# A change to a kernel

A Trainium2 kernel in raw Bass. Each change is traced through the code before it is run; then its result is given, and at the end why.

## The inputs

From the reference program:

~~~python
D_MODEL = 1024
BATCH = 1
SEQ = 256
DEPTH = 2
N_A_LAYERS = DEPTH // 2
N_B_LAYERS = DEPTH - N_A_LAYERS
HEAD_DIM = 64
N_HEADS = D_MODEL // HEAD_DIM
DECAY_LORA = 64
AAA_LORA = 64
GATE_LORA = 160
N_SHIFT_MIX = 6
GN_EPS = 64e-5
RMS_EPS = 1e-6
SB_BLOCK = 128
N_GROUPS = 4
EXPERTS_PER_GROUP = 4
N_EXPERTS = N_GROUPS * EXPERTS_PER_GROUP
TOP_K_INNER = 2
D_EXPERT = 256
kernel_name = "yoco_rwkv7_stickbreak_hmoe"
_drawn_inputs = setup_inputs
def setup_inputs(seed: int = 0) -> dict:
    key = jax.random.key(seed)
    ks = iter(jax.random.split(key, 48))
    C, H, N = D_MODEL, N_HEADS, HEAD_DIM
    nA, nB = N_A_LAYERS, N_B_LAYERS
    G, E, NE, F = N_GROUPS, EXPERTS_PER_GROUP, N_EXPERTS, D_EXPERT
    def nrm(shape, scale):
        return jax.random.normal(next(ks), shape, jnp.float32) * scale
    def unif(shape, lo, hi):
        return jax.random.uniform(next(ks), shape, jnp.float32, lo, hi)
    return {
        "x": nrm((BATCH, SEQ, C), 1.0),
        "norm_mix": 1.0 + nrm((DEPTH, C), 0.02),
        "norm_ffn": 1.0 + nrm((DEPTH, C), 0.02),
        "norm_kv": 1.0 + nrm((C,), 0.02),
        "norm_final": 1.0 + nrm((C,), 0.02),
        "rw_mix": unif((nA, N_SHIFT_MIX, C), 0.0, 1.0),
        "rw_w_rkv": nrm((nA, 3, C, C), C ** -0.5),
        "rw_w0": unif((nA, C), -5.0, -1.0),
        "rw_w1": nrm((nA, C, DECAY_LORA), C ** -0.5),
        "rw_w2": nrm((nA, DECAY_LORA, C), 0.1 * DECAY_LORA ** -0.5),
        "rw_a0": nrm((nA, C), 0.1),
        "rw_a1": nrm((nA, C, AAA_LORA), C ** -0.5),
        "rw_a2": nrm((nA, AAA_LORA, C), 0.1 * AAA_LORA ** -0.5),
        "rw_g1": nrm((nA, C, GATE_LORA), C ** -0.5),
        "rw_g2": nrm((nA, GATE_LORA, C), GATE_LORA ** -0.5),
        "rw_k_k": 0.85 + nrm((nA, C), 0.05),
        "rw_k_a": 1.0 + nrm((nA, C), 0.05),
        "rw_r_k": nrm((nA, H, N), 0.1),
        "rw_lnx_w": 1.0 + nrm((nA, C), 0.02),
        "rw_lnx_b": nrm((nA, C), 0.02),
        "rw_w_out": nrm((nA, C, C), C ** -0.5),
        "w_kv": nrm((C, 2 * C), C ** -0.5),
        "sb_w_q": nrm((nB, C, C), C ** -0.5),
        "sb_w_out": nrm((nB, C, C), C ** -0.5),
        "moe_w_group": nrm((DEPTH, C, G), C ** -0.5),
        "moe_b_group": nrm((DEPTH, G), 0.01),
        "moe_w_inner": nrm((DEPTH, C, G, E), C ** -0.5),
        "moe_b_inner": nrm((DEPTH, G, E), 0.01),
        "moe_w_gate": nrm((DEPTH, NE, C, F), C ** -0.5),
        "moe_w_up": nrm((DEPTH, NE, C, F), C ** -0.5),
        "moe_w_down": nrm((DEPTH, NE, F, C), F ** -0.5),
    }
def setup_inputs(seed=0):
    import zlib
    import numpy as np
    out = dict(_drawn_inputs(seed))
    spreads = {}
    factors = {'norm_kv': 3.517,
     'norm_final': 8.281,
     'rw_w1': 6.683,
     'rw_w2': 6.596,
     'rw_lnx_w': 2.965,
     'rw_lnx_b': 2.845,
     'moe_b_group': 3.046,
     'moe_b_inner': 7.629}
    for name, (base, spread) in spreads.items():
        noise = np.random.default_rng([zlib.crc32(name.encode()), seed]).standard_normal(out[name].shape)
        drawn = base * np.exp(spread * noise) if base else spread * noise
        out[name] = __import__('jax').numpy.asarray(drawn.astype(out[name].dtype))
    for name, factor in factors.items():
        out[name] = (out[name] * factor).astype(out[name].dtype)
    return out
~~~

## The kernel

This version passes the check below. Parts that the changes do not touch are left out, as marked.

~~~python
import concourse.bass as bass
from concourse import mybir
from contextlib import ExitStack
PHASES = ["rwkv", "moe0", "attn", "moe1"]
def trunk_program(nc, x, norm_mix, norm_ffn, norm_kv, norm_final,
                  rw_mix, rw_w_rkv, rw_w0, rw_w1, rw_w2, rw_a0, rw_a1, rw_a2, rw_g1, rw_g2,
                  rw_k_k, rw_k_a, rw_r_k, rw_lnx_w, rw_lnx_b, rw_w_out,
                  w_kv, sb_w_q, sb_w_out,
                  moe_w_group, moe_b_group, moe_w_inner, moe_b_inner,
                  moe_w_gate, moe_w_up, moe_w_down, out):
    f32, f32r = mybir.dt.float32, mybir.dt.float32r
    ALU, ACT, AX = mybir.AluOpType, mybir.ActivationFunctionType, mybir.AxisListType
    P = 128
# ... lines 14 to 25 left out
    HD = rw_r_k.shape[2]
    CH = 64
# ... lines 28 to 32 left out
    def load_dense(sp, dst, w, n, g, sem):
        v = w[g * HALF:(g + 1) * HALF, n * HALF:(n + 1) * HALF].rearrange("(b p) c -> p b c", p=P)
        for a in range(2):
            sp.dma_start(dst[:, 2 * a:2 * a + 2, :], v[:, 2 * a:2 * a + 2, :]).then_inc(sem, 16)
# ... lines 37 to 69 left out
    def load_no(kind, p, half=0):
        return LOADS.index((kind, p, half))
# ... lines 72 to 75 left out
    with ctx:
# ... lines 77 to 82 left out
        def place(name, shape, dt=f32, at=None):
            size = 4
            for s in shape[1:]:
                size *= s
            size = (size + 31) // 32 * 32
            if at is None:
                at = cursor[0]
                cursor[0] += size
            assert at + size <= SIZE, (name, at, size)
            return nc.alloc_sbuf_tensor_at(name, shape, dt, offset=ARENA + at)
        KB = 1024
# ... lines 94 to 123 left out
        xa_lo = place("xa_lo", [P, NC, T], f32r, at=XA_AT + 8 * KB)
        xb_hi = place("xb_hi", [P, NC, T], f32r, at=XA_AT + 16 * KB)
        xb_lo = place("xb_lo", [P, NC, T], f32r, at=XA_AT + 24 * KB)
        xt_hi = place("xt_hi", [P, NT, C], f32r, at=XA_AT + 16 * KB)
        xt_lo = place("xt_lo", [P, NT, C], f32r, at=XA_AT + 24 * KB)
        xs = place("xs", [P, NT, C], at=XA_AT + 32 * KB)
        prow = place("prow", [n_rows, P], at=XA_AT + 40 * KB)
        M0 = XA_AT + 40 * KB
# ... lines 132 to 157 left out
        token_int = place("token_int", [P, NT], mybir.dt.int32, at=off[0] + KB)
# ... lines 159 to 165 left out
        r_cmp = place("r_cmp", [P, NT * NR // EG, EG, 2 * EG], at=xe_at + KB)
# ... lines 167 to 169 left out
        r_t2 = place("r_t2", [P, NT, E], at=off[0] + KB // 2)
# ... lines 171 to 174 left out
        y_hi = [mplace("y_hi0", [P, 2, HALF], f32r), place("y_hi1", [P, 2, HALF], f32r, at=XA_AT + 32 * KB)]
        y_lo = [mplace("y_lo0", [P, 2, HALF], f32r), place("y_lo1", [P, 2, HALF], f32r, at=XA_AT + 36 * KB)]
        silu_g = place("silu_g", [P, NT, F], at=y_at)
        hact = place("hact", [P, NT, F], at=y_at + 2 * KB)
        hT = [place(f"hT{c}", [P, NF, T], at=y_at + (4 + 2 * c) * KB) for c in range(2)]
        assert off[0] <= R0 + 80 * KB
        def load_buf(i, at):
            return [place(f"load{i}_{c}", [P, 4, HALF], at=a) for c, a in enumerate(at)]
        load_bufs = [load_buf(0, (R0 + 80 * KB, R0 + 96 * KB)), load_buf(1, (R0 + 88 * KB, R0 + 104 * KB)),
                     load_buf(2, (R0, R0 + 8 * KB)), w_ring[0:2], w_ring[2:4],
                     load_buf(5, (32 * KB, 40 * KB)), load_buf(6, (48 * KB, 56 * KB))]
# ... lines 186 to 189 left out
        rstd_diag = place("rstd_diag", [P, NT, P], at=XA_AT + 32 * KB)
        rstd_row = place("rstd_row", [P, T], at=XA_AT + 33 * KB)
# ... lines 192 to 199 left out
        def rplace(name, shape, kb, dt=f32):
            return place(name, shape, dt, at=R0 + int(kb * KB))
# ... lines 202 to 224 left out
        ka_row = place("ka_row", [P, C], at=h_at + 4 * KB)
        off[0] = R0 + 108 * KB
        to_t = mplace("to_t", [P, P])
        before_t = mplace("before_t", [P, P])
        LEVELS = 6
        mask_t = mplace("mask_t", [P, P])
        level = [mplace(f"level{i}", [P, CH]) for i in range(LEVELS)]
        before_c = mplace("before_c", [P, CH])
        to_c = mplace("to_c", [P, CH])
        ident_c = mplace("ident_c", [P, CH])
        in_chunk = mplace("in_chunk", [P, 2])
        chunk_decay = mplace("chunk_decay", [P, NC, T // CH])
# ... lines 237 to 243 left out
        S = [None] + [rplace(f"state{c}", [P, 4, HD], 80 + c) for c in range(1, 4)]
        MT = [None] + [rplace(f"step_t{c}", [P, 4, HD], 83 + c) for c in range(1, 3)]
        QT = [None] + [rplace(f"out_t{c}", [P, 4, CH], kb) for c, kb in ((1, 86), (2, 87), (3, 80))]
        U = rplace("u_rows", [P, NT, HH, HD], 88)
        AT = rplace("AT", [P, 4, T], 0)
        BT = rplace("BT", [P, 4, T], 4)
        KT = rplace("KT", [P, 4, T], 8)
        RT = rplace("RT", [P, 4, T], 12)
        lnw_row = rplace("lnw_row", [P, C], 16)
        lnb_row = rplace("lnb_row", [P, C], 20)
        vb = rplace("vb", [P, HALF], 24)
        y_sq = rplace("y_sq", [P, NT, HALF], 26)
        y_m = rplace("y_m", [P, NT, 4, HH], 30)
        def chunked(name, kb):
            return [place(f"{name}{par}", [P, 8, CH], at=int((kb + 2 * par) * KB)) for par in range(2)]
        ArkT = chunked("ark_t", 24)
        ArbT = chunked("arb_t", 28)
# ... lines 261 to 266 stand in the diff
        PS = ctx.enter_context(nc.psum_tensor("ps", [P, 8, HALF], f32))
        ZT_BANK = (0, 2, 0, 2)
        x_loaded = sem("x_loaded")
        params_loaded = sem("params_loaded")
        router_loaded = sem("router_loaded")
        w_loaded = [sem(f"w_loaded{i}") for i in range(RING)]
        hi_ready = sem("hi_ready")
        lo_ready = sem("lo_ready")
        load_in = [sem(f"load_in{i}") for i in range(BUFS)]
        load_used = sem("load_used")
        y_half = sem("y_half")
# ... lines 278 to 307 left out
        for ph in PHASES:
            h_done[ph] = h_added
            if ph.startswith("moe"):
                k = int(ph[3])
                packed_sems[k] = {q: sem(f"packed{k}_{q}") for q in
                                  ("pick", "x_psum", "first_x_turns", "x_out", "slot_gates", "gates_out", "y_hi", "y_lo", "combined", "added")}
                norms[ph] = Norm(prev, [], halves=2, rows=False)
            if ph == "rwkv":
                norms[ph] = Norm(prev, [])
                rw = {q: sem(f"rw_{q}") for q in
                      ("hn_act", "lora_loaded", "rows_loaded", "late_loaded", "x_again",
# ... lines 319 to 322 left out
                       "p_psum", "xt_psum", "x_out", "xt_out", "xf_psum", "xf_out", "u_psum", "u_out",
# ... lines 324 to 341 left out
        def _(sp):
# ... lines 343 to 354 left out
            def dense(n):
                slot_free(n)
                w, half, g = dense_pieces[n]
                load_dense(sp, w_ring[n % RING], w, half, g, w_loaded[n % RING])
            def moe_loads(k):
# ... lines 360 to 369 left out
                for i, (kind, p, half) in enumerate(LOADS):
# ... lines 371 to 378 left out
                    for c in range(2):
                        dst, e = load_bufs[q][c], 2 * p + c
                        if kind == "in":
                            for a, w in ((0, moe_w_gate), (1, moe_w_up)):
                                rows = w[k, e, half * HALF:(half + 1) * HALF, :]
                                sp.dma_start(dst[:, 2 * a:2 * a + 2, :],
                                             rows.rearrange("(p q i) f -> p q (i f)", p=P, q=2)
                                             ).then_inc(load_in[q], 16)
                        else:
                            src = moe_w_down[k, e].rearrange("(f p) c -> p f c", p=P)
                            for f in range(NF):
                                sp.dma_start(dst[:, 2 * f:2 * f + 2, :].rearrange("p a c -> p (a c)"), src[:, f, :]
# ... lines 391 to 434 left out
        def _(pool):
# ... lines 436 to 485 left out
            def rwkv_masks():
# ... lines 487 to 489 left out
                link(sel(out=before_t[:, :], in_=causal[:, :], compare_op=ALU.is_ge, fill=0.0, base=0,
                         pattern=[[-CH, P // CH], [0, CH]], channel_multiplier=1))
                link(sel(out=to_t[:, :], in_=to_t[:, :], compare_op=ALU.is_ge, fill=0.0, base=0,
                         pattern=[[-CH, P // CH], [0, CH]], channel_multiplier=1))
                link(sel(out=in_chunk[:, 0:1], in_=ones[:, 0:1], compare_op=ALU.is_ge, fill=0.0, base=CH - 1,
                         pattern=[[0, 1]], channel_multiplier=-1))
                link(sel(out=in_chunk[:, 1:2], in_=ones[:, 0:1], compare_op=ALU.is_ge, fill=0.0, base=-CH,
                         pattern=[[0, 1]], channel_multiplier=1))
                def fold(dst, mask):
                    return nc.gpsimd.tensor_tensor(dst[:, :], mask[:, 0:CH], mask[:, CH:P], ALU.add)
# ... lines 500 to 502 left out
                link(nc.gpsimd.tensor_tensor(add_tiles[:, :], ident_c[:, 0:LT], ident_c[:, LT:CH], ALU.add))
                for i in range(LEVELS):
# ... lines 505 to 517 left out
                    if i < LEVELS - 1:
# ... lines 519 to 521 left out
            def rwkv_phase():
                for a in range(2):
                    c = slice(a * HALF, (a + 1) * HALF)
# ... lines 525 to 536 left out
                def to_mask(a):
                    for n, dst in enumerate((ArbT[0], ArbT[1], ArkT[0], ArkT[1])):
                        pool.wait_ge(rw["raw"], 4 * a + n + 1)
                        nc.gpsimd.tensor_tensor(dst[:, :, :], dst[:, :, :],
                                                to_c[:, :].unsqueeze(1).broadcast_to([P, 8, CH]), ALU.mult
                                                ).then_inc(rw["masked"], 1)
                def bonus_rows(a, j):
# ... lines 544 to 549 left out
                    c = slice(a * HALF, (a + 1) * HALF)
# ... lines 551 to 587 left out
        def _(act):
            def split_hi(n):
# ... lines 590 to 594 left out
                nc.scalar.activation(whi[n % HI][:, :, :], w_ring[n % RING][:, :, :], ACT.Copy).then_inc(hi_ready, 1)
# ... lines 596 to 607 left out
            def norm(nm):
                act.preload_act_table(ACT.Sqrt)
                for i, (col, hi, lo) in enumerate(nm.gains):
                    for bank in range(NC // 2):
# ... lines 612 to 615 left out
                        for b in (2 * bank, 2 * bank + 1):
                            m = nc.scalar.activation(hi[:, b, :], PS[:, 4 + bank, (b % 2) * T:(b % 2 + 1) * T],
                                                     ACT.Copy, scale=cols[:, col + b:col + b + 1])
# ... lines 619 to 629 left out
            def moe_phase(k):
# ... lines 631 to 637 left out
                def row_hi(j, a):
                    nc.scalar.activation(in_rows(xt_hi[:, j, :], a), by_row(h[:, j, :], a), ACT.Copy
                                         ).then_inc(s["xt_hi"], 1)
                def turned(i):
                    act.wait_ge(*nm.at("turned", i + 1))
                    nc.scalar.activation(xT[:, 2 * i:2 * i + 2, :].rearrange("p b t -> p (b t)"), PS[:, 4 + i, :],
                                         ACT.Copy).then_inc(s["xT_act"], 1)
# ... lines 645 to 655 left out
                nc.scalar.activation(lgT[:, :], PS[:, 0, 0:T], ACT.Copy).then_inc(s["lgT"], 1)
# ... lines 657 to 675 left out
            def packed_experts(k):
                s = packed_sems[k]
                def channels(q, a):
# ... lines 679 to 681 left out
                    for i in range(4):
                        b = 4 * a + i
                        m = nc.scalar.activation(xe[q % 2][:, b, :], PS[:, 2 + i // 2, i % 2 * T:(i % 2 + 1) * T],
                                                 ACT.Copy, scale=row_gains[:, k, b:b + 1])
# ... lines 686 to 693 left out
                def turned(p):
                    act.wait_ge(*ex(k, "hT_psum", 2 * p + 2))
                    nc.scalar.activation(hs[:, :, :].rearrange("p f t -> p (f t)"), PS[:, 5, 0:NF * P], ACT.Copy
                                         ).then_inc(expert_sems["hs"], 2)
                def y_part(p):
# ... lines 699 to 701 left out
                    nc.scalar.activation(y_hi[p % 2][:, :, :], PS[:, 0:2, :], ACT.Copy).then_inc(s["y_hi"], 2)
# ... lines 703 to 716 left out
                for a in range(2):
                    act.wait_ge(*((load_used, (k + 1) * NL) if a else (y_half, k + 1)))
                    nc.scalar.activation(y_hi[(NP - 1) % 2][:, a, :], PS[:, a, :], ACT.Copy).then_inc(s["y_hi"], 1)
            def all_experts(k):
                s = packed_sems[k]
                act.wait_ge(s["x_psum"], 3)
                for i in range(2):
                    nc.scalar.activation(xT[:, 4 * i:4 * i + 4, :].rearrange("p (n b) t -> p n (b t)", n=2),
                                         PS[:, 4 + 2 * i:6 + 2 * i, :], ACT.Copy).then_inc(s["x_out"], 1)
                gate_exps(k)
                for p in range(NP):
# ... lines 728 to 734 left out
                    for c in range(2):
                        act.wait_ge(*ex(k, "hT_psum", 2 * p + c + 1))
                        nc.scalar.activation(hT[c][:, :, :].rearrange("p f t -> p (f t)"), PS[:, 4 + 2 * c, :],
                                             ACT.Copy).then_inc(expert_sems["hs"], 1)
                for r in range(HI):
                    next_dense(k, r)
            def rwkv_phase():
# ... lines 742 to 745 left out
                for bank in range(4):
                    act.wait_ge(*nm.at("turned", bank + 1))
                    for b in (2 * bank, 2 * bank + 1):
                        m = nc.scalar.activation(hnT[:, b, :], PS[:, 4 + bank, (b % 2) * T:(b % 2 + 1) * T],
                                                 ACT.Copy, scale=cols[:, b:b + 1])
                    m.then_inc(rw["hn_act"], 1)
                def key_hi(q):
                    act.wait_ge(rw["mixed"], q + 1)
                    nc.scalar.activation(xa_hi[:, 2 * q:2 * q + 2, :], mixed_[0][:, 2 * q:2 * q + 2, :], ACT.Copy
                                         ).then_inc(rw["x_hi"], 1)
                def x_hi(i, dst, n, halves=(0, 1)):
                    act.wait_ge(rw["mixed"], i + 4)
                    for g in halves:
                        nc.scalar.activation(dst[:, 4 * g:4 * g + 4, :], mixed_[i][:, 4 * g:4 * g + 4, :], ACT.Copy
                                             ).then_inc(rw["x_hi"], 1)
                def out(dst, n, bank0, name, piece):
                    act.wait_ge(piece_used, piece + 1)
                    nc.scalar.activation(dst[:, :, n * HALF:(n + 1) * HALF], PS[:, bank0:bank0 + 2, :], ACT.Copy
# ... lines 764 to 777 left out
                nc.scalar.activation(za[0:LW, :], PS[0:LW, 5, 0:T], ACT.Copy).then_inc(rw["z"], 1)
# ... lines 779 to 782 left out
                for i, (dst, name) in enumerate(((sig, "sig"), (a_s, "a"))):
                    act.wait_ge(rw["lora2"], i + 1)
                    for j in range(NT):
                        nc.scalar.activation(dst[:, j, :].rearrange("p (a c) -> p a c", a=2),
# ... lines 787 to 805 left out
                def decays(a):
                    act.wait_ge(rw["cum"], a + 1)
                    for i, (dst, bank, sc) in enumerate(((e0, 4, -LOG_DECAY), (e1, 4, LOG_DECAY), (e0, 6, -LOG_DECAY))):
# ... lines 809 to 812 left out
                        nc.scalar.activation(dst[:, :, :], PS[:, bank:bank + 2, :], ACT.Exp, scale=sc
# ... lines 814 to 831 left out
                def gate_out(i):
                    a, j = i // 2, i % 2
                    act.wait_ge(rw["g_psum"], i + 1)
                    nc.scalar.activation(z_tok[:, j, a * HALF:(a + 1) * HALF], PS[:, 6 + j, :], ACT.Copy
                                         ).then_inc(rw["g_out"], 1)
                def y_out(a, j):
# ... lines 838 to 841 left out
                    for par in range(2):
                        m = nc.scalar.activation(y[:, par], PS[:, (6 + par) if j else (1 + 2 * par), 0:4 * HD].rearrange(
                            "p (b n) -> p b n", n=HD), ACT.Copy)
                    m.then_inc(rw["y_out"], 1)
                def zt_hi(i):
                    act.wait_ge(rw["zt_psum"], i + 1)
                    a, j = i // 2, i % 2
                    nc.scalar.activation(xa_hi[:, 4 * a:4 * a + 4, j * P:(j + 1) * P],
                                         PS[:, ZT_BANK[i], :].rearrange("p (b t) -> p b t", t=P), ACT.Copy
                                         ).then_inc(rw["zt_hi"], 1)
                def pair(par):
                    return PS[:, 2 * par:2 * par + 2, 0:4 * CH].rearrange("p q (m s) -> p q m s", s=CH)
                def by_parity(t):
                    return t[:, :, :].rearrange("p (m q) s -> p q m s", q=2)
                def x_out(a, l, par):
                    act.wait_ge(rw["p_psum"], 8 * a + 2 * (l - 1) + par + 1)
                    nc.scalar.activation(by_parity(X[par]), pair(par), ACT.Copy).then_inc(rw["x_out"], 1)
# ... lines 859 to 864 stand in the diff
                        nc.scalar.activation(flat(dst[par]), PS[:, 6 + par, :], ACT.Copy).then_inc(rw["raw"], 1)
                for a in range(2):
                    act.wait_ge(rw["turned"], 4 * a + 1)
                    nc.scalar.activation(AT[:, :, :].rearrange("p (a b) t -> p a (b t)", a=2), PS[:, 4:6, :],
                                         ACT.Copy).then_inc(rw["t_act"], 1)
                    act.wait_ge(rw["turned"], 4 * a + 3)
                    nc.scalar.activation(KT[:, :, :].rearrange("p (a b) t -> p a (b t)", a=2), PS[:, 2:4, :],
                                         ACT.Copy).then_inc(rw["t_act"], 1)
                    gate_out(2 * a)
                    xt_out(a, 0, 0)
                    gate_out(2 * a + 1)
                    xt_out(a, 0, 1)
                    for l in range(1, LEVELS - 1):
                        for par in range(2):
                            x_out(a, l, par)
                        if l == 1:
# ... lines 881 to 888 stand in the diff
                                square(1)
                            if l == 2:
                                std(0)
                                std(1)
                    act.wait_ge(rw["xf_psum"], 4 * a + 1)
                    nc.scalar.activation(by_parity(XT[0]), pair(0), ACT.Copy).then_inc(rw["xf_out"], 1)
                    for par in range(2):
                        act.wait_ge(rw["xf_psum"], 4 * a + par + 3)
                        nc.scalar.activation(flat(X[par]), PS[:, 2 * par, :], ACT.Copy).then_inc(rw["xf_out"], 1)
                    if a == 0:
# ... lines 899 to 917 left out
            def attn_phase():
                s, nb = at_, base["attn"]
                norm(norms["attn"])
                def v_out(n):
                    act.wait_ge(piece_used, nb + 2 * n + 10)
                    for j in range(NT):
                        m = nc.scalar.activation(v_att[:, j, n * HALF:(n + 1) * HALF], PS[:, 6 + j, :], ACT.Copy,
# ... lines 925 to 943 left out
                def o_hi(pr):
                    act.wait_ge(s["o_psum"], pr + 1)
                    nc.scalar.activation(xa_hi[:, pr, :], PS[:, 4 + pr % 2, 0:T], ACT.Copy).then_inc(s["o_hi"], 1)
                split_next(nb)
                act.wait_ge(s["row_psum"], 1)
                nc.scalar.activation(rstd_row[:, :], PS[:, 4, 0:T], ACT.Copy).then_inc(s["row"], 1)
# ... lines 950 to 984 left out
        def _(dve):
# ... lines 986 to 1036 left out
            def moe_phase(k):
# ... lines 1038 to 1061 left out
                link(nc.vector.tensor_reduce(rank[:, :, :].rearrange("p j (s i) -> p (j s) i", i=EG), r_cmp[:, :, :, :],
                                             AX.X, ALU.add))
# ... lines 1064 to 1074 left out
                link(nc.vector.tensor_reduce(n_max[:, :], PS[:, 1, NT * E:(NT + 1) * E], AX.X, ALU.max))
# ... lines 1076 to 1088 left out
            def gate_weights(k):
# ... lines 1090 to 1092 left out
                link(nc.vector.tensor_reduce(r_s[:, 0, :], lg[:, :, 0:G], AX.X, ALU.max))
# ... lines 1094 to 1101 left out
                nc.vector.tensor_reduce(r_s[:, 1, :], r_t1[:, :, :], AX.X, ALU.add)
                link(nc.vector.tensor_tensor(r_t2[:, :, :], lg[:, :, G:NR], r_second[:, :, :], ALU.mult))
                link(nc.vector.tensor_reduce(r_s[:, 2, :], r_t2[:, :, :], AX.X, ALU.add))
                nc.vector.tensor_tensor(r_s[:, 3, :], r_s[:, 2, :], r_s[:, 1, :], ALU.subtract).then_inc(s["gate_args"], 1)
                dve.wait_ge(s["gate_exps"], k * PER["gate_exps"] + 1)
                link(nc.vector.tensor_reduce(r_s[:, 9, :], r_eg[:, :, :], AX.X, ALU.add))
# ... lines 1108 to 1134 left out
            def packed_experts(k):
                s = packed_sems[k]
                def gates_out(p):
# ... lines 1138 to 1141 left out
                    for c in range(2):
                        o, e = slice(c * SLOTS, (c + 1) * SLOTS), 2 * p + c
# ... lines 1144 to 1231 left out
            def rwkv_phase():
# ... lines 1233 to 1288 left out
                def half(t, a):
# ... lines 1290 to 1380 left out
                def zt_lo(i):
                    dve.wait_ge(rw["zt_hi"], i + 1)
                    a, j = i // 2, i % 2
                    dst = (slice(None), slice(4 * a, 4 * a + 4), slice(j * P, (j + 1) * P))
                    nc.vector.tensor_tensor(xa_lo[dst], PS[:, ZT_BANK[i], :].rearrange("p (b t) -> p b t", t=P),
                                            xa_hi[dst].bitcast(f32), ALU.subtract).then_inc(rw["zt_lo"], 1)
# ... lines 1387 to 1390 left out
                def four(m):
                    return m[:, :].unsqueeze(1).broadcast_to([P, 4, CH])
                def quarter(bank, k):
                    return PS[:, bank, k * 4 * CH:(k + 1) * 4 * CH].rearrange("p (b n) -> p b n", n=CH)
                dve.wait_ge(rw["masks"], 1)
                for a in range(2):
# ... lines 1397 to 1402 left out
                    for par in range(2):
                        dve.wait_ge(rw["m_psum"], 5 * a + 1)
                        link(nc.vector.tensor_tensor(X[par][:, :, :], blocks(4 + par), by_block(level[0]), ALU.mult))
                        nc.vector.tensor_tensor(X[par][:, :, :], X[par][:, :, :], by_block(ident_c), ALU.add
                                                ).then_inc(rw["x_out"], 1)
                        dve.wait_ge(rw["m_psum"], 5 * a + 2)
                        link(nc.vector.scalar_tensor_tensor(out=NT_[par][:, :, :], in0=blocks(2 * par), scalar=-1.0,
                                                            in1=by_block(before_c), op0=ALU.mult, op1=ALU.mult))
                        nc.vector.tensor_tensor(NT_[par][:, :, :], NT_[par][:, :, :], by_block(ident_c), ALU.add
                                                ).then_inc(rw["nt_out"], 1)
                    for l in range(1, LEVELS):
                        for par in range(2):
                            dve.wait_ge(rw["w_psum"], 10 * a + 2 * (l - 1) + par + 1)
                            nc.vector.tensor_tensor(two(W_[par]), pair(par),
                                                    level[l][:, :].unsqueeze(1).unsqueeze(1).broadcast_to([P, 2, 4, CH]),
# ... lines 1418 to 1437 left out
                    nc.vector.tensor_copy(XT[1][:, :, :].rearrange("p (m q) s -> p q m s", q=2), pair(1)).then_inc(rw["xf_out"], 1)
# ... lines 1439 to 1454 left out
                    def out_t(c):
                        dve.wait_ge(rw["c_psum"], 4 * a + 2)
                        nc.vector.tensor_tensor(QT[c][:, :, :], quarter(2 * (c % 2), c // 2 * (c % 2)),
                                                RT[:, :, c * CH:(c + 1) * CH], ALU.add).then_inc(rw["c_out"], 1)
# ... lines 1459 to 1569 left out
            for j in range(NT):
                for a in range(2):
                    c = slice(a * HALF, (a + 1) * HALF)
# ... lines 1573 to 1576 left out
        def _(pe):
# ... lines 1578 to 1581 left out
            def stay_warm(n, bank):
                for _ in range(n):
# ... lines 1584 to 1601 left out
            def three(dst, xh, xl, wh, wl, start, stop):
                nc.tensor.matmul(dst, xh, wh, start=start, stop=False)
                nc.tensor.matmul(dst, xh, wl, start=False, stop=False)
                return nc.tensor.matmul(dst, xl, wh, start=False, stop=stop)
# ... lines 1606 to 1614 left out
            def channel_major(n, xh, xl, bank0):
                pe.wait_ge(lo_ready, n + 1)
                g = dense_pieces[n][2]
                for co in range(4):
                    dst = PS[:, bank0 + co // 2, (co % 2) * T:(co % 2 + 1) * T]
                    for i in range(4):
# ... lines 1621 to 1623 left out
                        m = three(dst, wh, wl, xh[:, b, :], xl[:, b, :], b == 0 and co % 2 == 0,
                                  b == NC - 1 and co % 2 == 1)
                m.then_inc(piece_used, 1)
            def rwkv_phase():
# ... lines 1628 to 1633 left out
                for i, (bank, c0, n) in enumerate(((4, 0, LW), (5, LW, LW), (6, 2 * LW, P), (7, 2 * LW + P, LG - P))):
# ... lines 1635 to 1638 left out
                    for b in range(NC):
                        mm = nc.tensor.matmul(PS[0:n, bank, 0:T], lora1[:, b, c0:c0 + n], src[:, b, :],
                                              start=b == 0, stop=b == NC - 1)
                    if i != 2:
                        mm.then_inc(rw["lora1"], 1)
                for i, (zz, w2) in enumerate(((zw, w2x), (za, a2x))):
# ... lines 1645 to 1649 left out
                    for j in range(NT):
                        for a in range(2):
                            mm = nc.tensor.matmul(PS[:, 4 * i + 2 * j + a, :], zz[:, j * P:(j + 1) * P],
                                                  w2[:, a * HALF:(a + 1) * HALF], start=True, stop=True)
                    mm.then_inc(rw["lora2"], 1)
# ... lines 1655 to 1659 left out
                def cumulate(a):
                    for i, mask in enumerate((to_t, before_t)):
                        for j in range(NT):
                            mm = nc.tensor.matmul(PS[:, 4 + 2 * i + j, :], mask[:, :],
                                                  sig[:, j, a * HALF:(a + 1) * HALF], start=True, stop=True)
                    mm.then_inc(rw["cum"], 1)
# ... lines 1666 to 1674 left out
                for b in range(NC):
                    for j in range(NT):
                        mm = nc.tensor.matmul(PS[:, 0, 4 * b + 2 * j:4 * b + 2 * j + 2], sig[:, j, b * P:(b + 1) * P],
                                              in_chunk[:, :], start=True, stop=True)
                mm.then_inc(rw["cd_psum"], 1)
# ... lines 1680 to 1682 left out
                for a in range(2):
                    pe.wait_ge(rw["decay_used"], 3 * a + 3)
                    for i, (src, bank) in enumerate(((kk, 4), (a_s, 0), (k_s, 2), (r_s_, 6))):
                        if a and i in (1, 3):
                            pe.wait_ge(rw["y_out"], 1 + i // 2)
                        for bl in range(4):
                            for j in range(NT):
                                mm = nc.tensor.transpose(
                                    PS[:, bank + bl // 2, (bl % 2) * T + j * P:(bl % 2) * T + (j + 1) * P],
                                    src[:, j, (4 * a + bl) * P:(4 * a + bl + 1) * P], ident[:, :])
                        mm.then_inc(rw["turned"], 1)
# ... lines 1694 to 1709 left out
            def z_turned(i):
# ... lines 1711 to 1714 left out
                for bl in range(4):
                    mm = nc.tensor.transpose(PS[:, ZT_BANK[i], bl * P:(bl + 1) * P],
                                             z_tok[:, j, (4 * a + bl) * P:(4 * a + bl + 1) * P], ident[:, :])
                mm.then_inc(rw["zt_psum"], 1)
            def tiles():
                return [(2 * m + q, hf, slice(CH * hf, CH * hf + CH), slice(CH * q, CH * q + CH))
                        for m in range(4) for hf in range(2) for q in range(2)]
            def natural(bank, n, half):
                return PS[half, bank, n * CH:(n + 1) * CH]
            def products(left, right, bank0, step):
                for n in range(8):
                    for hf in range(2):
                        half = slice(CH * hf, CH * hf + CH)
                        j, b = n // 4, n % 4
                        t = slice(j * P + CH * hf, j * P + CH * hf + CH)
                        for par in range(2):
                            o = slice(HD * par, HD * par + HD)
                            mm = nc.tensor.matmul(natural(bank0 + step * par, n, half), left[o, b, t],
                                                  right[o, b, t], start=True, stop=True)
# ... lines 1734 to 1742 stand in the diff
                                             X[par][:, 2 * m:2 * m + 2, :].rearrange("p q s -> p (q s)"),
                                             ident[:, :])
                mm.then_inc(rw["xt_psum"], 1)
            def inverses(a):
                pe.wait_ge(rw["t_act"], 2 * a + 1)
                pe.wait_ge(rw["t_dve"], 2 * a + 1)
                products(AT, BT, 4, 1)
                pe.wait_ge(rw["t_act"], 2 * a + 2)
                products(BT, AT, 0, 2)
                pe.wait_ge(rw["t_dve"], 2 * a + 2)
                gate(2 * a)
                for l in range(1, LEVELS):
                    for par in range(2):
                        pe.wait_ge(rw["x_out"], 10 * a + 2 * (l - 1) + par + 1)
                        if l == 1:
                            turn_x(par)
                            pe.wait_ge(rw["nt_out"], 2 * a + par + 1)
                            lower(par, l, a)
                            if par == 0:
# ... lines 1762 to 1768 stand in the diff
                    if l == 2:
                        pe.wait_ge(rw["raw"], 4 * a + 2)
                        products(KT, RT, 6, 1)
                    if l == 3:
                        pe.wait_ge(rw["raw"], 4 * a + 4)
                        products(KT, AT, 6, 1)
                    if l == 4:
                        values(a)
                    for par in range(2):
# ... lines 1778 to 1790 stand in the diff
                    j, b = n // 4, n % 4
                    for par in range(2):
                        c = (HH * a + 2 * b + par) * HD
                        mm = nc.tensor.matmul(natural(6 + par, n, half), AakT[par][half, n, :], v_s[half, j, c:c + HD],
                                              start=True, stop=True)
                mm.then_inc(rw["u_psum"], 1)
            def gate(i):
                a, j = i // 2, i % 2
                c = slice(a * HALF, (a + 1) * HALF)
                pe.wait_ge(rw["late_loaded"], 16 * 5)
                nc.tensor.matmul(PS[:, 6 + j, :], zg[:, j * P:(j + 1) * P], g2a[:, c], start=True, stop=False)
                nc.tensor.matmul(PS[:, 6 + j, :], zg2[:, j * P:(j + 1) * P], g2b[:, c], start=False, stop=True
                                 ).then_inc(rw["g_psum"], 1)
            def chunks(a):
                heads = [(b, par, slice(HD * par, HD * par + HD), (HH * a + 2 * b + par) * HD)
                         for b in range(4) for par in range(2)]
                def rows(c):
                    return c // 2, slice(CH * (c % 2), CH * (c % 2) + CH)
# ... lines 1809 to 1815 left out
                def from_rows(c):
                    j, t = rows(c)
                    for b, par, o, ch in heads:
                        mm = nc.tensor.matmul(sums(c, o, b), a_s[t, j, ch:ch + HD], U[t, j, 2 * b + par, :],
                                              start=False, stop=c == 0 and b == 3)
                    mm.then_inc(rw["s_psum"], 1)
                def y_at(j, par, t, b):
                    return PS[t, (6 + par) if j else (1 + 2 * par), b * HD:(b + 1) * HD]
                def own(j):
                    for left, right in ((ArkT, None), (ArbT, U)):
                        for b, par, o, ch in heads:
                            for hf in range(2):
                                t = slice(CH * hf, CH * hf + CH)
                                v = v_s[t, j, ch:ch + HD] if right is None else U[t, j, 2 * b + par, :]
                                mm = nc.tensor.matmul(y_at(j, par, t, b), left[par][t, 4 * j + b, :], v,
                                                      start=right is None and b == 0,
                                                      stop=j + hf == 0 and b == 3 and right is not None)
                    mm.then_inc(rw["c_psum"], 1)
                def step(c):
                    pe.wait_ge(rw["s_out"], 3 * a + c)
                    pe.wait_ge(rw["s_psum"], 5 * a + 2 * c)
                    for b, par, o, ch in heads:
                        mm = nc.tensor.matmul(sums(c, o, b), MT[c][o, b, :], S[c][o, b, :], start=False, stop=b == 3)
                    mm.then_inc(rw["s_psum"], 1)
                def read(c):
                    j, t = rows(c)
                    pe.wait_ge(rw["c_out"], 4 * a + c + 1)
                    for b, par, o, ch in heads:
                        mm = nc.tensor.matmul(y_at(j, par, t, b), QT[c][o, b, :], S[c][o, b, :],
                                              start=False, stop=b == 3)
                    if c % 2:
                        mm.then_inc(rw["y_psum"], 1)
# ... lines 1848 to 1850 left out
                for par in range(2):
                    for n, hf, half, al in tiles():
                        j, b = n // 4, n % 4
                        c = (HH * a + 2 * b + par) * HD
                        mm = nc.tensor.matmul(natural(2 * par, n, half), XT[par][half, n, :],
                                              kk[half, j, c:c + HD], start=True, stop=True)
                    mm.then_inc(rw["xf_psum"], 1)
                for par in range(2):
                    pe.wait_ge(rw["u_out"], 4 * a + par + 1)
                    for n, hf, half, al in tiles():
                        mm = nc.tensor.matmul(natural(1 + 2 * par, n, half), XT[par][half, n, :],
                                              CY[par][half, n, :], start=True, stop=True)
                    mm.then_inc(rw["u_psum"], 1)
                pe.wait_ge(rw["xf_out"], 4 * a + 4)
                for b, par, o, ch in heads:
                    for c, bank in ((1, 7), (2, 6)):
                        j, t = rows(c)
                        mm = nc.tensor.matmul(PS[o, bank, b * HD:(b + 1) * HD], X[par][t, 4 * j + b, :],
                                              a_s[t, j, ch:ch + HD], start=True, stop=True)
                mm.then_inc(rw["c_psum"], 1)
                pe.wait_ge(rw["masked"], 4 * a + 4)
                for c in (1, 2, 3):
                    j, t = rows(c)
                    for b, par, o, ch in heads:
                        q = c // 2 * (c % 2) * 4 + b
                        mm = nc.tensor.matmul(PS[o, 2 * (c % 2), q * CH:(q + 1) * CH], X[par][t, 4 * j + b, :],
                                              ArbT[par][t, 4 * j + b, :], start=True, stop=True)
                mm.then_inc(rw["c_psum"], 1)
# ... lines 1879 to 1893 left out
            def attn_phase():
# ... lines 1895 to 1937 left out
                def mix_values(pr):
# ... lines 1939 to 1942 left out
                    for hh in range(2):
                        o, c = hh * HD, (2 * pr + hh) * HD
                        a = att[pr % 4][:, hh, :]
                        dst = PS[o:o + HD, 4 + pr % 2, :]
                        nc.tensor.matmul(dst[:, 0:T], v_att[:, 0, c:c + HD], a[:, 0:T], start=True, stop=False)
                        m = nc.tensor.matmul(dst[:, P:T], v_att[:, 1, c:c + HD], a[:, T:ZW], start=False, stop=True)
# ... lines 1949 to 1994 left out
            def moe_phase(k):
# ... lines 1996 to 1999 left out
                for b in range(NC):
                    if b % 2 == 0:
                        pe.wait_ge(s["xT_act" if b < 4 else "xT_dve"], k * 2 + b % 4 // 2 + 1)
                    o = slice(b % 4 * LT, (b % 4 + 1) * LT)
# ... lines 2004 to 2026 left out
            def gather(k, q, a):
# ... lines 2028 to 2030 left out
                for i in range(4):
                    b = slice((4 * a + i) * P, (4 * a + i + 1) * P)
# ... lines 2033 to 2045 left out
            def packed_experts(k):
                s = packed_sems[k]
                def rows(c):
                    return slice(c * SLOTS, (c + 1) * SLOTS)
                def gather_gates(p):
# ... lines 2051 to 2054 left out
                    for j in range(NT):
                        for part, g_ in enumerate((gates_hi, gates_lo)):
                            o = slice(p % 2 * P, (p % 2 + 1) * P)
# ... lines 2058 to 2060 left out
                def gate_up(p, half):
                    q, c0 = p // 2, p % 2 * P
                    if p + half == 0:
                        pe.wait_ge(s["first_x_turns"], 2)
                    else:
                        pe.wait_ge(s["x_out"], max(2 * q + half, 1))
                    w = [by_rows(t) for t in loaded(k, load_no("in", p, half))]
                    for i in range(4):
                        b = 4 * half + i
# ... lines 2070 to 2205 left out
~~~

## The check

Each version is built for the chip and then run in the instruction-level simulator with its race detector on. The run must end, and the outputs must be finite and agree with the reference within bounds. A version can fail by a data race, a semaphore race, a deadlock, NaN or inf, wrong values, a read of memory that it has not written, or a refusal by the build. The simulator fills memory that was never written with NaN and refuses most reads of bytes that still belong to an earlier tile.

## Change 1, to the kernel above

~~~diff
--- before.py
+++ after.py
@@ -261,6 +261,7 @@
         NT_ = chunked("n_t", 40)
         X = chunked("inv", 44)
         XT = chunked("inv_t", 48)
+        XT_both = place("inv_t_both", [P, 4, 4 * CH], at=48 * KB)
         W_ = chunked("w_lev", 52)
         AakT = chunked("aak_t", 64)
         CY = chunked("cy", 68)
@@ -859,6 +860,11 @@
                 def xt_out(a, l, par):
                     act.wait_ge(rw["xt_psum"], 10 * a + 2 * l + par + 1)
                     nc.scalar.activation(flat(XT[par]), PS[:, 4 + par, :], ACT.Copy).then_inc(rw["xt_out"], 1)
+                def both_turned_out(a, l):
+                    act.wait_ge(rw["xt_psum"], 10 * a + 2 * l + 2)
+                    nc.scalar.activation(XT_both[:, :, :].rearrange("p (q v) c -> p q v c", q=2),
+                                         PS[:, 4:6, :].rearrange("p v (q c) -> p q v c", q=2), ACT.Copy
+                                         ).then_inc(rw["xt_out"], 2)
                 def raw_out(a, i, dst):
                     act.wait_ge(rw["m_psum"], 5 * a + i)
                     for par in range(2):
@@ -881,8 +887,7 @@
                             raw_out(a, 3, ArbT)
                         if l == 2:
                             raw_out(a, 4, ArkT)
-                        for par in range(2):
-                            xt_out(a, l, par)
+                        both_turned_out(a, l)
                         if a:
                             if l == 1:
                                 square(0)
@@ -1734,9 +1739,16 @@
                 mm.then_inc(rw["m_psum"], 1)
             def lower(par, l, a):
                 for n, hf, half, al in tiles():
-                    mm = nc.tensor.matmul(PS[al, 2 * par + hf, n // 2 * CH:(n // 2 + 1) * CH], NT_[par][half, n, :],
-                                          X[par][half, n, :], start=True, stop=True)
+                    o, _ = turned_at(l, n, hf)
+                    mm = nc.tensor.matmul(PS[o, 2 * par + hf, n // 2 * CH:(n // 2 + 1) * CH], NT_[par][half, n, :],
+                                          X[par][half, inverse_at(l, n, hf), :], start=True, stop=True)
                 mm.then_inc(rw["w_psum"], 1)
+            def inverse_at(l, n, hf):
+                return 2 * (n // 2) + (turned_at(l - 1, n, hf)[0].start // CH if l > 1 else n % 2)
+            def turned_at(l, n, hf):
+                m, q = n // 2, n % 2
+                here, there = (q, hf ^ q) if l % 2 else (hf ^ q, q)
+                return slice(CH * here, CH * here + CH), 2 * m + hf if l == 1 else 4 * there + m
             def turn_x(par):
                 for m in range(4):
                     mm = nc.tensor.transpose(PS[:, 4 + par, m * P:(m + 1) * P],
@@ -1762,7 +1774,6 @@
                                 gate(2 * a + 1)
                         else:
                             lower(par, l, a)
-                            turn_x(par)
                     if l == 1:
                         pe.wait_ge(rw["g_out"], 2 * a + 2)
                         products(BT, RT, 6, 1)
@@ -1778,13 +1789,23 @@
                         pe.wait_ge(rw["w_out"], 10 * a + 2 * (l - 1) + par + 1)
                         pe.wait_ge(rw["xt_out"], 10 * a + 2 * (l - 1) + par + 1)
                         for n, hf, half, al in tiles():
-                            xt, w = XT[par][al, 2 * (n // 2) + hf, :], W_[par][al, 4 * hf + n // 2, :]
-                            dst = PS[half, 2 * par + n % 2, n // 2 * CH:(n // 2 + 1) * CH]
+                            o, i = turned_at(l, n, hf)
+                            xt, w = XT[par][o, i, :], W_[par][o, 4 * hf + n // 2, :]
+                            dst = PS[half, 2 * par + o.start // CH, n // 2 * CH:(n // 2 + 1) * CH]
                             if l < LEVELS - 1:
                                 mm = nc.tensor.matmul(dst, xt, w, start=True, stop=True)
                             else:
                                 mm = nc.tensor.matmul(dst, w, xt, start=True, stop=True)
                         mm.then_inc(rw["p_psum" if l < LEVELS - 1 else "xf_psum"], 1)
+                    if l < LEVELS - 1:
+                        for par in range(2):
+                            for n, hf, half, al in tiles():
+                                o, i = turned_at(l, n, hf)
+                                to, _ = turned_at(l + 1, n, hf)
+                                c = (4 * par + n // 2) * CH
+                                mm = nc.tensor.matmul(PS[to, 4 + o.start // CH, c:c + CH], W_[par][o, 4 * hf + n // 2, :],
+                                                      XT[par][o, i, :], start=True, stop=True)
+                            mm.then_inc(rw["xt_psum"], 1)
             def values(a):
                 pe.wait_ge(rw["aak"], 2 * a + 2)
                 for n, hf, half, al in tiles():
~~~

### Trace

1. The diff, hunk by hunk.
 - (a) `XT_both` is a second name, `[P, 4, 4*CH]`, at 48 KB over `inv_t0/1`.
 - (b) ACT gains `both_turned_out(a, l)`. It reads PSUM banks 4 and 5, writes `XT_both`, waits on `xt_psum` and adds 2 to `xt_out`.
 - (c) ACT's per-level loop calls it in place of two `xt_out` calls.
 - (d) `lower` takes its output partitions from `turned_at` and its `X` slot from `inverse_at`. Both helpers are new.
 - (e) PE drops `turn_x(par)` for l > 1.
 - (f) The product loop uses `turned_at` for partitions, slot and bank. For l < 5 a new loop computes the transposed inverse into banks 4 and 5 and increments `xt_psum`.

2. Hunk (a), extent. Each `inv_t` is 8*64*4 = 2048 bytes, at 48 KB and 50 KB. `XT_both` is 4*256*4 = 4096 bytes at 48 KB, which covers exactly those two. Row v = 0,1 of `XT_both` is `XT[0]` slots 0-3 and 4-7, and rows 2,3 are `XT[1]`. `W_` begins at 52 KB, so nothing spills.

3. Hunk (b), layout. The output `(q v) c` gives `XT[q]`, slots 4v..4v+3. The input `p v (q c)` gives bank 4+v, columns 256q..256q+255. So `XT[par]` slot 4v+m comes from bank 4+v, column (4*par+m)*64. PE writes `c = (4 * par + n // 2) * CH` in bank `4 + o.start // CH`, so v must be here(l). The reader at l+1 uses slot `4 * there + m`. For l odd, here = q, and for l+1 even, there = q. For l even, here = hf^q, and for l+1 odd, there = hf^q. The two agree. The partition written is `to`, here(l+1), which is also the partition read. Each operand has three free dimensions plus the partition, and reading two banks in one ACT instruction already occurs in the `AT` copy. ScalarE may read PSUM and write SBUF.

4. Is l = 1 still consistent with `turn_x`? That transpose takes slots 2m, 2m+1 of `X` from all 128 partitions. Block (half hf, slot 2m+q) lands at partitions 64q, columns m*128 + 64hf, which is slot 2m+hf. `turned_at(1, ...)` returns here = q and index 2m+hf. It agrees, and the two old `xt_out(a, 0, par)` copies still move banks 4 and 5 flat.

5. Hunk (d): which `X` slot does `lower` read at l = 2? The l = 1 product goes to `PS[half, 2*par + here(1), m]`, and `x_out` copies bank q' to slot 2m+q'. `inverse_at(2)` is 2m + here(1) = 2m+q. At l = 3, here(2) = hf^q was the bank, and the slot is 2m+(hf^q). For n=1, hf=1: here(2) = 0, bank 2par, slot 0 on partitions 64-127. The occupant of (64-127, slot 1) is then n=0, hf=1. The map is one to one, since hf fixes the half and hf^q runs over both slots.

6. `lower` writes `PS[o, 2*par+hf, m]`, and `two(W_)` stores bank hf to slot 4hf+m on the same partitions. The product reads `W_[par][o, 4*hf + n//2]` with the same `o`. Does moving a block to the other half spoil the level mask? The mask line broadcasts `level[l]` over blocks. The printed `fold` adds columns 0-63 and 64-127 of a chunk-diagonal mask, which would leave both halves alike. How `level` itself is folded is left out. The blocks (hf, q=0) and (hf, q=1) already took different halves under that mask while being the same kind of chunk block, so both halves must carry the same pattern.

7. The algebra: the next inverse is `XT.T @ W` = X W. Its transpose is `W.T @ XT`, which is `matmul(dst, W, XT)`, the form the last level already used. Both operands start on `o`. At l = 5, here = q, so the bank is 2par+q as before, and `by_parity(XT[0])` restores slot n in half hf. The DVE copy `XT[1]` has the same form. The final layout is natural again.

8. PE row tiles. The Trainium skill states that writes from different row tiles into one bank and quadrant collide. In `lower` the row half is hf and the bank 2par+hf. In the product the row half is `o` and the bank 2par+o/64. In the new loop the row half is `o` and the bank 4+o/64. Row r always writes its own bank, so par 0 and par 1 sharing banks 4 and 5 remain on one row tile per bank. Each matmul is a single `start=True, stop=True`, so cleared bits of a neighbour lose no sum. Columns (4par+m)*64 run 0..448, ending at 512 within the bank.

9. Semaphore counts. With a = 0, `turn_x` brings `xt_psum` to 1 and 2, and the new loops bring 3,4 (l=1) to 9,10 (l=4). `both_turned_out(0,1)` waits for 4, and l=4 waits for 10. `xt_out` goes 1, 2, 4, 6, 8, 10. PE waits at l=2 for 3 and 4, and at l=5 for 9 and 10. At a = 1 the base is 10 on both. Each has one incrementing engine. An increment of 2 on ACT has precedent in `y_hi`.

10. The removed `turn_x` waited on `x_out`. Do banks 4 and 5 stay protected? Before the new loop at l, PE has passed both waits for `xt_out` at level l-1, so ACT's read of both banks is complete. At l=1 the same waits cover the two single copies. DVE's read of banks 4 and 5 for the first `X` precedes its `x_out` increment, awaited before `turn_x`.

11. Can ACT overwrite `XT` during PE's reads? It waits for the par 1 increment at the end of the new loop, and every `XT` read of level l is issued earlier. The Trainium skill's tensor engine page says matmuls complete in program order, so those reads are done. `W_` is rewritten by DVE only after `w_psum` of l+1, whose matmuls follow the new loop. `X` is rewritten after `p_psum` of l, behind `lower`.

12. Waiting cycle? ACT at l=1 does `x_out` twice, then `raw_out(a, 3)` on `m_psum` 5a+3, then waits for `xt_psum`. PE issues `products(BT, RT, 6, 1)` before the l=1 products and needs no further ACT step before the new loop but the two single `xt_out` copies, which lie ahead of ACT's l=1 steps. At l=2 the `raw` 4a+2 it awaits comes from `raw_out` 3, already ahead in ACT's order; at l=3, `raw` 4a+4 comes from l=2. For a=1, `square` and `std` follow the copy as before. No cycle appears.

13. Bank conflicts during the longer two-bank read: PE next enters `lower` (banks 0-3), products in 6 and 7, or `values` in 6 and 7. The printed DVE work uses `pair(par)`, banks 0-3. The left-out DVE lines were not altered.

14. Weighing: no step ended in a fault. The riskiest access is ACT's write through `XT_both` over `XT`, read by PE under another name. It is closed by `xt_psum` 10a+2l+2 before it and, at PE's next level, `xt_out` 10a+2l+par+1 after it. Rounding differs only by a swap of matmul operands. The forecast is that the version passes; the residual risk lies in unprinted users of banks 4 and 5.

Verdict before the run: it passes the check (chance of passing: 88 in 100).

### Result

The version read memory that it had not written, or went out of bounds.

~~~text
RuntimeError: Attempt to read data for sbuf tensor inv_t0_235 (id: 193) accessed memory that's potentially conflicting with
  - inv_t_both_237 (line 92, 
~~~

## Trying a fix

The message, cut after "line 92,", refuses a read of `inv_t0_235` over bytes that conflict with `inv_t_both_237`. Line 92 is the `nc.alloc_sbuf_tensor_at` return in `place`. `chunked("inv_t", 48)` places two 2048-byte tensors at 48 and 50 KB; the added `XT_both` places a third tensor of 4096 bytes on both. At l = 1 ACT's `both_turned_out` writes under `XT_both`, which takes the bytes over, and at l = 2 PE reads `XT[par][o, i, :]` under `inv_t0`. The semaphores order those accesses, but do not make the two names one tensor. The added `XT_both` placement sets the fault off. Each of these reads must use the tensor that last wrote its bytes. Making both `XT` entries slices of one tensor supplies this at the declaration and keeps the single two-bank copy; the flat copies and final copies follow.

~~~diff
--- before.py
+++ after.py
@@ -261,6 +261,6 @@
         NT_ = chunked("n_t", 40)
         X = chunked("inv", 44)
-        XT = chunked("inv_t", 48)
-        XT_both = place("inv_t_both", [P, 4, 4 * CH], at=48 * KB)
+        XT_both = place("inv_t_both", [P, 16, CH], at=48 * KB)
+        XT = [XT_both[:, 8 * par:8 * par + 8, :] for par in range(2)]
         W_ = chunked("w_lev", 52)
         AakT = chunked("aak_t", 64)
@@ -863,5 +863,5 @@
                 def both_turned_out(a, l):
                     act.wait_ge(rw["xt_psum"], 10 * a + 2 * l + 2)
-                    nc.scalar.activation(XT_both[:, :, :].rearrange("p (q v) c -> p q v c", q=2),
+                    nc.scalar.activation(XT_both[:, :, :].rearrange("p (q v m) s -> p q v (m s)", q=2, v=2),
                                          PS[:, 4:6, :].rearrange("p v (q c) -> p q v c", q=2), ACT.Copy
                                          ).then_inc(rw["xt_out"], 2)
~~~

Every `XT` access now names `inv_t_both`, so the copy no longer takes bytes from another tensor. The 16 slots of 256 bytes still total 4096; slot 8*par + 4*v + m matches the old layout, and the copy keeps its 2 by 2 by 256 shape. No semaphore count changes. The new risk is that `flat`, whose body is not printed, or a second slice does not accept a view; a hidden fault in the later levels is less likely. Chance of passing: 85 in 100.

The patched version passed the check.

The run confirms that slices of one tensor are accepted and that no second fault was hidden; the patched version was not run on a chip. Addresses, instructions' work and semaphores are as before, so the patch only quiets the check over a program that does the same. It gives up neither the two-bank copy nor any overlap. The read at l = 2 is the code's order: the message names a tensor, not an instruction.

## Why change 1 failed

The deciding rule is the stated check: the simulator refuses most reads of bytes that still belong to another tile, PE's matmul read of `XT` here among them, whichever engine wrote them and however well the accesses are ordered. Before the change each turned inverse was written and read under its own name, `XT[par]`, so writer and reader always agreed.

The fault lay in naming. On a chip an operand is a start address and steps, as the Trainium skill's SBUF page states, so only the checker objects to this alias (not run on a chip).

The trace in hindsight. The forecast was wrong. Step 2 computed the overlap exactly, "covers exactly those two", and closed on "nothing spills". It checked extent only and took two allocations over the same bytes for interchangeable names. Step 14 even picked out the access, "ACT's write through `XT_both` over `XT`, read by PE under another name", and closed it with semaphore counts, which order the accesses but do not change which tensor owns the bytes. It also put the residual risk in unprinted users of banks 4 and 5, while the fault lay in the printed SBUF placements.

The check's own text, "refuses most reads of bytes that still belong to an earlier tile", together with the overlapping placements and no printed write through `XT` between `both_turned_out(a, 1)` and PE's l = 2 read, pointed to the refusal before the run.

Step 3's address map and step 9's counts hold: the patched version keeps both and passed.

To carry over. When a change adds a second allocation over live bytes so that one instruction can cover several buffers, check that each read uses the tensor that last wrote those bytes; in this simulator matching addresses and correct semaphores are not enough, while slices of one tensor are accepted.
